# A change to a kernel

A Trainium2 kernel in raw Bass. Each change is traced through the code before it is run; then its result is given, and at the end why.

## The inputs

From the reference program:

~~~python
D_MODEL = 1024
BATCH = 1
SEQ = 256
DEPTH = 1
PLE_DIM = 256
CHUNK = 128
A_GROUPS = 8
A_GROUP_DIM = D_MODEL // A_GROUPS
A_WIDTH = A_GROUPS * A_GROUP_DIM
B_HEADS = 8
B_QK_DIM = 64
B_V_DIM = 2 * B_QK_DIM
B_QK_WIDTH = B_HEADS * 2 * B_QK_DIM
B_WIDTH = B_HEADS * B_V_DIM
Q_BLOCK = 128
ROPE_THETA = 10000.0
LN_EPS = 1e-5
RMS_EPS = 1e-5
DEEPNORM_ALPHA = (2 * DEPTH) ** 0.25
DEEPNORM_BETA = (8 * DEPTH) ** -0.25
IN_SIZES = (A_WIDTH, A_WIDTH, A_WIDTH, B_QK_WIDTH, B_QK_WIDTH, B_WIDTH, B_WIDTH, D_MODEL, D_MODEL)
IN_WIDTH = sum(IN_SIZES)
IN_OFFSETS = tuple(int(o) for o in np.cumsum(IN_SIZES)[:-1])
B_V_OFFSET = 3 * A_WIDTH + 2 * B_QK_WIDTH
MLA_HEADS = 8
MLA_Q_LORA = 256
MLA_KV_LORA = 128
MLA_NOPE = 64
MLA_ROPE = 32
MLA_V = 64
MLA_QK = MLA_NOPE + MLA_ROPE
MLA_WIDTH = MLA_HEADS * MLA_V
FOX_HEADS = 8
FOX_HEAD_DIM = 64
FOX_WIDTH = FOX_HEADS * FOX_HEAD_DIM
IN_COLS = MLA_Q_LORA + MLA_KV_LORA + MLA_ROPE + 3 * FOX_WIDTH + FOX_HEADS + 2 * D_MODEL
def setup_inputs(seed=0):
    out = dict(first_inputs(seed))
    for name, value in second_inputs(seed + 1).items():
        if name != "x":
            out[name + "_2"] = value
    return out
def setup_inputs(seed=0):
    import zlib
    import numpy as np
    out = dict(_drawn_inputs(seed))
    spreads = {}
    factors = {'a_ln_g': 5.131,
     'a_ln_b': 5.83,
     'a_b_s': 2.785,
     'b_lam_k1': 8.0,
     'b_lam_q2': 8.0,
     'b_subln_g': 6.486,
     'g_mix_norm_2': 3.579,
     'g_q_lat_2': 8.0,
     'g_kv_lat_2': 6.692,
     'g_final_2': 7.84,
     'g_ffn_norm_2': 2.908}
    for name, (base, spread) in spreads.items():
        noise = np.random.default_rng([zlib.crc32(name.encode()), seed]).standard_normal(out[name].shape)
        drawn = base * np.exp(spread * noise) if base else spread * noise
        out[name] = __import__('jax').numpy.asarray(drawn.astype(out[name].dtype))
    for name, factor in factors.items():
        out[name] = (out[name] * factor).astype(out[name].dtype)
    return out
~~~

## The kernel

This version passes the check below. Parts that the changes do not touch are left out, as marked.

~~~python
from contextlib import ExitStack
import concourse.bass as bass
from concourse import mybir
F32 = mybir.dt.float32
I32 = mybir.dt.int32
F32R = mybir.dt.float32r
ALU = mybir.AluOpType
ACT = mybir.ActivationFunctionType
AX = mybir.AxisListType
NS = 5
NH = 6
NE = 9
# ... lines 13 to 53 left out
def two_blocks(nc, D, out):
    ctx = ExitStack()
    with ctx:
        def sem(name):
            return ctx.enter_context(nc.semaphore(name))
        base = -(-nc.sbuf_base // 32) * 32
        ctx.enter_context(nc.sbuf_tensor("slab", [128, (nc.sbuf_usable_end - base) // 4 - 16], F32))
# ... lines 61 to 69 left out
        ident = place("ident", [128, 128])
        stri_at = pos[0]
        stri = place("stri", [128, 128])
        ones = place("ones", [128, 128])
# ... lines 74 to 96 left out
        L0 = place("L0", [128, 2, 8, 256], F32R)
# ... lines 98 to 152 left out
        PS = [ctx.enter_context(nc.psum_tensor(f"ps{i}", [128, 512], F32)) for i in range(8)]
# ... lines 154 to 213 left out
        for name in ("q0 q1 k0 k1 aln v0 v1 za0 za1 ua0 ua1 va0 va1 zb0 zb1 gb0 gb1 ga0 ga1 "
                     "pg0 pg1 ple ba0 ba1 bb0 bb1 ln wo0 wo1 c0 fq fk up fv g0 g1 g2 g3 of0 of1 "
                     "om0 om1 wp0 wp1").split():
# ... lines 217 to 236 left out
            elif name == "c0":
                for h in range(2):
                    add_weights("c0", D["w_lat_2"][h], 424)
        slot_sem = [sem(f"slot{j}") for j in range(NS)]
        slot_at, slot_n = [], [0] * NS
        for i, (_, parts) in enumerate(loads):
            slot_n[i % NS] += 16 * len(parts)
            slot_at.append(slot_n[i % NS])
        last_piece = {i: g for g, (i, *_) in enumerate(pieces)}
        order = [name for name in blocks]
        nloads, npieces = len(loads), len(pieces)
        BEHIND = (("bb0 bb1", 4), ("wo0 wo1", 4), ("c0", 4), ("om0 om1", 3), ("wp0 wp1", 4))
# ... lines 249 to 268 left out
        bank_of = {name: 2 * (n % 2) for n, name in enumerate(order)}
# ... lines 270 to 278 left out
        first_of = {name: pieces[blocks[name][0]][0] for name in ("g3", "wp0", "wp1")}
        early = {first_of["g3"]: "shared", first_of["wp0"] + 1: 0, first_of["wp1"]: 1}
# ... lines 281 to 348 left out
        SHARED = ("c0", "fq", "fk", "fv")
# ... lines 350 to 404 left out
        AFTER = {"v0": "qT", "za0": "kT", "ga0": "yaT", "ba0": "ybT"}
        for name in order:
# ... lines 407 to 420 left out
            if name in AFTER:
                aux_turn(AFTER[name], "va" if name in ("v0", "za0") else "v")
# ... lines 423 to 432 left out
            if name == "c0":
# ... lines 434 to 436 left out
            if name == "wp1":
# ... lines 438 to 495 left out
        def bank(name):
            return PS[bank_no[name]]
        def was_in_bank(name):
            return was_in[name]
        first_a, first_v = sem("first_a"), sem("first_v")
# ... lines 501 to 508 left out
        PAIR_TO = {"yaT": (L1, 0), "ybT": (L0, 0), "mT": (L1, 0), "hT": (L0, 0), "omT": (L1, 0), "ofT": (L1, 4),
                   "mT2": (L0, 0)}
        def pair_of(name, m, j0, q):
            L, k0 = PAIR_TO[name]
            return L[:, q, k0 + j0:k0 + j0 + 4, tok(m)]
        def stats_at(n):
            return 16 + 16 * (n % 3)
        consts = (
            (posi[:, :], D["pos"]), (invf[:, :], row("k_invf", 48)), (cols[:, :], D["cols"]), (brd[:, :], row("small", 456)),
            (ident[:, :], D["k_mats"][:, 0]), (mneg[:, :], D["k_mats"][:, 3]), (tri[:, :], D["k_mats"][:, 1]),
# ... lines 519 to 550 left out
        def ov_tensor(e):
# ... lines 552 to 554 left out
            with e.Fori(0, 64) as i:
                e.wait_ge(ov_w, i * 48 + 48)
                for m in range(2):
                    for w, o in ((wgk_, 0), (wuk_, 256)):
                        for k in range(8):
                            x = e.matmul(PS[m][:, o:o + 256], ht3[:, k, 128 * m:128 * m + 128], w[:, k],
# ... lines 561 to 563 left out
                for m in range(2):
                    for j in range(2):
                        x = e.transpose(PS[2][:, 256 * m + 128 * j:256 * m + 128 * j + 128],
                                        sh_[:, m, 256 + 128 * j:384 + 128 * j], ident[:, :])
                x.then_inc(ov_pe, 1)
                e.wait_ge(ov_act, i * 3 + 3)
                for m in range(2):
                    for c in range(2):
                        for j in range(2):
                            x = e.matmul(PS[4 + 2 * m + c][:, :],
# ... lines 574 to 577 left out
        def ov_scalar(e):
            e.wait_ge(comb, COMB)
            e.wait_ge(aux_v.sem, aux_v.n)
            with e.Fori(0, 64) as i:
                for m in range(2):
                    e.wait_ge(ov_pe, i * 4 + 2 + m)
                    e.activation(sh_[:, m, 0:256], PS[m][:, 0:256], ACT.Silu).then_inc(ov_act, 1)
                e.wait_ge(ov_pe, i * 4 + 4)
                e.activation(sh_[:, :, 512:768], PS[2][:, :].rearrange("p (m n) -> p m n", m=2), ACT.Copy)\
                 .then_inc(ov_act, 1)
            e.wait_ge(ov_bank, 16)
        def ov_vector(e):
            e.wait_ge(comb, COMB)
            e.wait_ge(aux_a.sem, aux_a.n)
            for m in range(2):
                for c in range(2):
                    e.tensor_copy(fb[:, m, half(c)], PS[4 + 2 * m + c][:, :]).then_inc(ov_bank, 1)
            e.wait_ge(ov_bank, 4)
            for n in range(4, 8):
                e.memset(PS[n][:, :], 0.0).then_inc(ov_bank, 1)
            with e.Fori(0, 64) as i:
                for m in range(2):
                    e.wait_ge(ov_act, i * 3 + 1 + m)
                    e.scalar_tensor_tensor(out=sh_[:, m, 256:512], in0=PS[m][:, 256:512],
# ... lines 602 to 604 left out
            for m in range(2):
                for c in range(2):
                    b = PS[4 + 2 * m + c]
                    e.tensor_tensor(b[:, :], b[:, :], gate[:, half(c)], ALU.mult).then_inc(ov_bank, 1)
            e.wait_ge(ov_bank, 12)
            for m in range(2):
                for c in range(2):
                    b = PS[4 + 2 * m + c]
# ... lines 613 to 616 left out
        def _(e):
# ... lines 618 to 713 left out
        def _(e):
# ... lines 715 to 748 left out
            w.wait_ge(pe_w, both(blocks["k0"][1]))
            quarter(0)
            quarter(1)
            for n in range(nq):
# ... lines 753 to 758 left out
                if n % 4 == 0 and in_turn[n // 4] == 4:
                    w.wait_ge(pe_w, both(blocks["c0"][-1]))
# ... lines 761 to 768 left out
            for u, pairs in enumerate(UNITS):
# ... lines 770 to 777 left out
                for r in range(2):
                    s = slice(64 * r, 64 * r + 64)
                    for i in pairs:
                        one = ident[s, 64 * r + 2 * i:64 * r + 2 * i + 2]
# ... lines 782 to 791 left out
        def _(e):
            w = Waits(e)
            def mm(o, l, r, start, stop):
                return e.matmul(o, l, r, start=start, stop=stop)
            def tr(o, i):
                n = i.shape[0]
                return e.transpose(o, i, ident[0:n, 0:n])
# ... lines 799 to 826 left out
            def spread_tokens(name, m, src, diag, ready):
                for j0 in (0, 4):
                    b = take((name, m, j0))
                    ready(m, j0)
                    for j in range(4):
                        x = mm(b[:, 128 * j:128 * j + 128], src(m, j0 + j), diag(m), True, True)
                    taken(x)
            def mod_sum(c):
# ... lines 835 to 839 left out
                if kind in (2, 5):
                    x = mm(b[:, :], ones[:, :], acc, True, True)
                elif kind in (0, 1):
                    for f in range(4):
                        x = mm(b[:, f:f + 1], acc[:, 128 * f:128 * f + 128], ones[:, 0:1], True, True)
                else:
                    both_halves = macc.rearrange("p h (k q) -> p (h k) q", k=4)
                    for k in range(8):
                        x = mm(b[:, k:k + 1], both_halves[:, k], ones[:, 0:1], True, True)
# ... lines 849 to 854 left out
            def project(lead, L, ready, at={}):
                for name in names_of[lead]:
                    for c in MOD_SUM.get(name, ()):
                        mod_sum(c)
                four = len(blocks[lead]) == 4
                for s, (_, halves) in enumerate(steps_of[lead]):
                    for g, m in halves:
                        w.wait_ge(hi, g + 1)
                        hi_g, lo_g = hi_of(g), pieces[g][3]
                        name, n = block_of[g]
                        o = PS[bank_of[name] + m][:, 0:pieces[g][2]]
                        if n == 0 and two_before[name]:
                            w.wait_ge(*evacuated(two_before[name], m))
                        for k in range(2):
                            kk = 2 * n + k
                            ready(m, kk)
                            mm(o, L[:, 0, kk, tok(m)], hi_g[:, k, :], kk == 0, False)
                            mm(o, L[:, 1, kk, tok(m)], hi_g[:, k, :], False, False)
                        w.wait_ge(lo, g + 1)
                        for k in range(2):
                            kk = 2 * n + k
                            x = mm(o, L[:, 0, kk, tok(m)], lo_g[:, k, :], False, kk == 2 * len(blocks[name]) - 1)
                        x.then_inc(pe_w, 1)
                    if s == 1 and four:
                        between(lead, 0)
                    if s in at:
                        at[s]()
                between(lead, 1 if four else 0)
            def scores(names, q, k, n):
                w.wait_ge(masks_set, 1)
                banks = [take(names[u]) for u in range(2)]
                for b in banks:
                    mm(b[:, 0:256], identr[:, :], mnegr[:, :], True, False)
                for j, (qt, kt) in enumerate(((0, 0), (1, 1), (1, 0))):
                    for u, b in enumerate(banks):
                        x = mm(b[:, 128 * j:128 * j + 128], q(u)[:, tok(qt)], k(u)[:, tok(kt)], j == 2, j >= 1)
                        if j == 2:
                            taken(x)
            def weigh(b, n, v, d):
                c = len(v)
                for qt in range(2):
                    for u in range(c):
                        o = b[:, (qt * c + u) * d:(qt * c + u) * d + d]
                        a = att[:, n % 2, 384 * u:384 * u + 384]
                        for kt in range(qt + 1):
                            j = 0 if qt == 0 else 2 - kt
                            x = mm(o, a[:, 128 * j:128 * j + 128], v[u](kt), kt == 0, kt == qt)
                taken(x)
            def head(s):
                if 1 <= s < 9:
                    b = take(("t", s - 1))
                    w.wait_ge(prob, s)
                    for j in range(3):
                        x = tr(b[:, 128 * j:128 * j + 128], ex[:, (s - 1) % 3, 0, 128 * j:128 * j + 128])
                    taken(x)
                if s >= 2:
                    b = take(("o", s - 2))
                    wait_read(("t", s - 2))
                    w.wait_ge(*evacuated("v1", 1))
                    weigh(b, s - 2, [lambda kt: VV[:, kt, 128 * (s - 2):128 * (s - 2) + 128]], 128)
                if s < 8:
                    wait_turned("qT")
                    wait_turned("kT")
                    scores([("s", s, u) for u in range(2)], lambda u: QTF[64 * u:64 * u + 64, s, :],
                           lambda u: KTF[64 * u:64 * u + 64, s, :], s)
            def pair(n0, s, width, v):
                n = n0 + s
                if 1 <= s < 5:
                    wait_read(("s2", n - 1, 1))
                    for u in range(2):
                        b = take(("t2", n - 1, u))
                        for j in range(3):
                            x = tr(b[:, 128 * j:128 * j + 128], ex[:, (n - 1) % 3, u, 128 * j:128 * j + 128])
                        taken(x)
                if s >= 2:
                    b = take(("o2", n - 2))
                    wait_read(("t2", n - 2, 0), ("t2", n - 2, 1))
                    if n0:
                        wait_read(("kv", 1, 0), ("kv", 1, 1))
                    else:
                        w.wait_ge(*evacuated("fv", 0))
                        w.wait_ge(*evacuated("fv", 1))
                    weigh(b, n - 2, [lambda kt, u=u: v[:, kt, 64 * (2 * (s - 2) + u):64 * (2 * (s - 2) + u) + 64]
                                     for u in range(2)], 64)
                if s < 4:
                    wait_turned("qm" if n0 else "qf")
                    wait_turned("km" if n0 else "kf")
                    scores([("s2", n, u) for u in range(2)], lambda u: QM[0:width, 2 * s + u, :],
                           lambda u: KMT[0:width, 2 * s + u, :], n)
            def x_ready(m, kk):
                w.wait_ge(x_lo, kk // 2 + 1)
            def l_ready(name):
                return lambda m, kk: w.wait_ge(*read((name, m, 4 * (kk // 4))))
            def h_ready(m, kk):
                w.wait_ge(h_lo, 2 * m + kk // 4 + 1)
# ... lines 950 to 956 stand in the diff
                project(name, L0, x_ready)
            turn("kT", lambda m, j: ROT[:, m, 128 * j:128 * j + 128], lambda m, j0: w.wait_ge(roped, 4))
            for name in ("za1", "ua0", "ua1", "va0", "va1", "zb0", "zb1", "gb0"):
                project(name, L0, x_ready)
            for m in range(2):
                for c in range(2):
                    b = take(("sa", m, c))
                    w.wait_ge(ws_set, 1)
                    w.wait_ge(va_n, 2)
                    for j in range(4):
                        g = 4 * c + j
                        x = mm(b[:, 128 * j:128 * j + 128], wsT[:, g, :], VA[:, m, 128 * g:128 * g + 128], True, True)
                    taken(x)
            for name in ("gb1", "ga0"):
                project(name, L0, x_ready)
            turn("yaT", lambda m, j: UA[:, m, 128 * j:128 * j + 128], lambda m, j0: w.wait_ge(ya_set, 2))
            for name in ("ga1", "pg0", "pg1"):
                project(name, L0, x_ready)
            for name in ("ple0", "ple1"):
                project(name, pL, lambda m, kk: w.wait_ge(p_lo, 1))
            project("ba0", L1, l_ready("yaT"))
            turn("ybT", lambda m, j: OO[:, m, 128 * j:128 * j + 128], lambda m, j0: w.wait_ge(yb_set, m + 1))
            project("ba1", L1, l_ready("yaT"))
            def merged_turn(m):
                turn_tokens("mT", m, lambda m, j: GA[:, m, 128 * j:128 * j + 128],
                            lambda m, j0: w.wait_ge(merged, 2 * m + j0 // 4 + 1))
            def h_turn(m):
                spread_tokens("hT", m, lambda m, j: R[:, m, 128 * j:128 * j + 128], DIAG, lambda m, j0: w.wait_ge(xn_set, m + 1))
            project("bb0", L0, l_ready("ybT"), {9: lambda: merged_turn(0)})
            project("wo0", L1, l_ready("mT"), {1: lambda: merged_turn(1)})
# ... lines 987 to 994 stand in the diff
            for m in range(2):
                b = take(("lT", m))
                w.wait_ge(lat_set, 1)
                for j in range(3):
                    x = tr(b[:, 128 * j:128 * j + 128], PR[:, m, 128 * j:128 * j + 128])
                taken(x)
            b = take("F")
            w.wait_ge(lf_set, 1)
            mm(b[:, 0:8], tri[:, :], FZ[:, 0:8], True, True)
            mm(b[:, 8:16], tri[:, :], FZ[:, 8:16], True, False)
            taken(mm(b[:, 8:16], ones[:, :], FZ[:, 0:8], False, True))
            def latents_up():
                wait_read(("lT", 0), ("lT", 1))
                for c in range(2):
                    for m in range(2):
                        b = take(("qu", c, m))
                        w.wait_ge(up_in, 32)
                        for k in range(2):
                            x = mm(b[:, 0:384], LT[:, k, tok(m)], wq_up[:, k, 384 * c:384 * c + 384], k == 0, k == 1)
                        taken(x)
                for c in range(2):
                    for m in range(2):
                        b = take(("kv", c, m))
                        taken(mm(b[:, :], LT[:, 2, tok(m)], wkv_up[:, half(c)], True, True))
            def middle():
                latents_up()
                fox_turns()
            def fox_turns():
                turn("qf", lambda m, j: heads(FQ, m, 66)[:, j, :], lambda m, j0: w.wait_ge(fx_set, 1), width=66)
                turn("kf", lambda m, j: heads(FK, m, 66)[:, j, :], lambda m, j0: w.wait_ge(fx_set, 2), width=66)
            project("fv", L0, h_ready, {1: middle})
            for name in ("g0", "g1"):
                project(name, L0, h_ready)
            turn("qm", lambda m, j: QU[:, m, 96 * j:96 * j + 96], lambda m, j0: w.wait_ge(roped2, 2), width=96)
            turn("km", lambda m, j: KM[:, m, 96 * j:96 * j + 96], lambda m, j0: w.wait_ge(roped2, 4), width=96)
            project("g2", L0, h_ready)
            turn("ofT", lambda m, j: mla_o[:, m, 128 * j:128 * j + 128], lambda m, j0: wait_read(("o2", 3)), (0,))
            project("g3", L0, h_ready)
            for name in ("of0", "of1"):
                project(name, L1[:, :, 4:8, :], l_ready("ofT"))
            turn("omT", lambda m, j: mla_o[:, m, 128 * j:128 * j + 128], lambda m, j0: wait_read(("o2", 7)), (0,))
            def merged_turn2(m):
                turn_tokens("mT2", m, lambda m, j: GB2[:, m, 128 * j:128 * j + 128],
                            lambda m, j0: w.wait_ge(merged2, 2 * m + j0 // 4 + 1))
            project("om0", L1, l_ready("omT"), {4: lambda: merged_turn2(0)})
            wrg = w_shared.rearrange("p (k n) -> p k n", k=8)
            wsd = w_sd.rearrange("p (k n) -> p k n", k=2)
            def h3_turn(m):
                w.wait_ge(*evacuated("wp0", m))
                w.wait_ge(*evacuated("wp1", m))
                turn_tokens("h3T", m, lambda m, j: xp[:, m, :].rearrange("p (f k) -> p k f", k=8)[:, j, :],
                            lambda m, j0: w.wait_ge(xp_set, m + 1))
            def route(b, m, ks):
                w.wait_ge(shared_in, 16)
                for k in ks:
                    if k % 4 < 2:
                        w.wait_ge(first_a if k > 3 else first_v, m + 1)
                    else:
                        wait_read(("h3T", m, 4 * (k // 4)))
                    x = mm(b[:, 256 * m:256 * m + 256], ht3[:, k, tok(m)], wrg[:, k, :], k == 4, k == 3)
                return x
            def shared_rest(b, m, ks):
                w.wait_ge(shb_in, 16)
                for k in ks:
                    x = mm(b[:, 0:320], ht3[:, k, tok(m)], shb[:, k, :], k == 0, k == 7)
                return x
            def h3_back(m):
                turn_tokens("h3", m, lambda m, j: ht3[:, j, tok(m)], lambda m, j0: wait_read(("h3T", m, j0)))
            project("wp0", L0, l_ready("mT2"), {1: lambda: merged_turn2(1), 10: lambda: h3_turn(0)})
            for c in MOD_SUM["end"]:
# ... lines 1065 to 1070 stand in the diff
            taken(route(br, 1, (4, 5, 6, 7, 0, 1, 2, 3)))
            h3_back(1)
            taken(shared_rest(take(("sh", 0)), 0, range(8)))
            b1 = take(("sh", 1))
            shared_rest(b1, 1, (0,))
            b = take("rank")
            w.wait_ge(sel_set, 1)
            mm(b[:, 0:128], stri[:, :], SEL.rearrange("p m e -> p (m e)"), True, True)
            taken(mm(b[:, 128:256], ones[:, :], SEL.rearrange("p m e -> p (m e)"), True, True))
            taken(shared_rest(b1, 1, range(1, 8)))
            def turn_shared():
                b = take("sT")
                for m in range(2):
                    wait_read(("sh", m))
                    for j in range(2):
                        x = tr(b[:, 256 * m + 128 * j:256 * m + 128 * j + 128], sh_[:, m, 128 * j:128 * j + 128])
                taken(x)
            def turn_ranks():
                b = take("rT")
                w.wait_ge(rk_set, 2)
                for m in range(2):
                    x = tr(b[:, tok(m)], rkz[:, m].rearrange("p r e -> p (r e)"))
                taken(x)
            def turn_gates():
                b = take("gT")
                w.wait_ge(gt_set, 2)
                for m in range(2):
                    x = tr(b[:, tok(m)], gtt[:, m].rearrange("p r e -> p (r e)"))
                taken(x)
            def gather(g, ks=range(8)):
                for k in ks:
                    b = take(("g", g, k))
                    for m in range(2):
                        wait_read(("h3", m, 4 * (k // 4)))
                        w.wait_ge(pick, 2 * g + m + 1)
                        flat_ = b[:, :]
                        o = bass.AP(flat_.tensor, flat_.offset + 32 * m,
                                    [list(flat_.ap[0]), [256 + 32 - 64 * m, 2], [64, 4], [1, 32]])
                        for q in range(2):
                            x = mm(o, h3hl[:, q, m, 128 * k:128 * k + 128],
                                   pp[m].rearrange("p (h e c) -> p h e c", h=2, e=4), q == 0, q == 1)
                    taken(x)
            def turn_p(u):
                b = take(("p", u))
                wait_read("rT", "gT")
                w.wait_ge(two_set, u + 1)
                if len(UNITS[u]) == 1:
                    taken(mm(b[:, :], two[u % 2][:, 0, :], rgt[:, :, :].rearrange("p a t -> p (a t)"), True, True))
                else:
                    for m in range(2):
                        x = mm(b[:, 256 * m:256 * m + 256], two[u % 2][:, m, :], rgt[:, :, tok(m)], True, True)
                    taken(x)
            def gate_up(i):
                b = take(("gu", i))
                s = 128 * (i % 4)
                for n, o in (("g", 0), ("u", 256)):
                    w.wait_ge(*here2((n, i)))
                    for k in range(8):
                        wait_read(("g", i // 4, k))
                        for q in range(2):
                            x = mm(b[64 * q:64 * q + 64, o:o + 256], xe[:, k, s + 64 * q:s + 64 * q + 64],
                                   slot2((n, i))[:, 2048 * q + 256 * k:2048 * q + 256 * k + 256], k == 0, k == 7)
                    taken(x)
            def onto(n, l, r, stop, opened=False, start=False):
                return e.matmul(PS[n][:, :], l, r, start=start, stop=stop, skip_group_check=not opened)
            def combine(i, m):
                u = unit_of[i]
                wait_read(("p", u), ("d", i, 0), ("d", i, 1))
                if i == 0:
                    wait_turned("h3")
                    wait_read("router", *(("g", 0, k) for k in range(4, 8)), *aux_names[aux_dense - 4:aux_dense],
                              *(("mod", k) for k in MOD_SUM["end"]))
                if i == NG:
                    w.wait_ge(banks_v, 4)
                for c in range(2):
                    for q in range(2):
                        x = onto(4 + 2 * m + c, ppt[:, u % 4, tok(m)], y_of(i)[:, q, half(c)], i >= NG - 1 and q == 1,
                                 i < NG, i == 0 and q == 0)
                x.then_inc(comb, 1)
            def combine_unit(u):
# ... lines 1151 to 1178 left out
            def down(i):
                wait_read(("h", i))
                hT = hb if i == NP - 1 else hh[:, 2, :]
                for c in range(2):
# ... lines 1183 to 1186 left out
                    for j in range(2):
                        for q in range(2):
                            a = 2048 * c + 1024 * q + 512 * j
                            x = mm(b[64 * q:64 * q + 64, :], hT[:, 128 * j + 64 * q:128 * j + 64 * q + 64],
# ... lines 1191 to 1242 left out
        def _(e):
# ... lines 1244 to 1251 left out
            def keep(name, dst, f, pre=None):
                for m in range(2):
                    if (name, m) in ev_a.at:
# ... lines 1255 to 1257 left out
                        act(dst(m), PS[bank_of[name] + m][:, 0:pieces[blocks[name][0]][2]], f).then_inc(ev_a.sem, 1)
            def set_up():
# ... lines 1260 to 1270 left out
                for t, (base_, n2) in enumerate(((0, 64), (4, 32))):
                    for _ in range(10):
# ... lines 1273 to 1277 left out
            def layer_norm():
                w.wait_ge(vln_v, 1)
                act(st[:, 68:70], st[:, 68:70], ACT.Sqrt).then_inc(vln_a, 1)
                for _ in range(4):
                    yield
            def head_norm():
# ... lines 1284 to 1291 left out
                for _ in range(7):
# ... lines 1293 to 1331 left out
            def project(name, dst=None, f=ACT.Copy, pre=None, at={}):
                four = len(blocks[name]) == 4
                for n, (t, _) in enumerate(steps_of[name]):
                    for g in ready_with[t]:
                        i, view, *_ = pieces[g]
                        if g < 4:
                            w.wait_ge(xt_in[g], 16)
                            act(L0[:, 0, 2 * g:2 * g + 2, :], XTF[:, 2 * g:2 * g + 2, :], ACT.Copy).then_inc(x_hi, 1)
                        w.wait_ge(*((halves_in[i], 16) if g in (0, 2) else (slot_sem[i % NS], slot_at[i])))
                        if g >= NH:
                            w.wait_ge(pe_w, both(g - NH))
                        act(hi_of(g), view, ACT.Copy).then_inc(hi, 1)
                        if g > 3:
                            side.step(STEPS)
                    if n == 1 and four:
                        for h in HEADS_IN.get(name, ()):
                            weights_of_head(h)
                        for n0, q in pairs_in(name, 0):
                            weights_of_pair(n0, q)
                    if n == 2 and four:
                        for h in HEADS_IN.get(name, ()):
                            probs_of_head(h)
                        for n0, q in pairs_in(name, 0):
                            probs_of_pair(n0, q)
                    if n in at:
                        at[n]()
                if dst:
                    keep(name, dst, f, pre)
                for n0, q in pairs_in(name, 1 if four else 0):
                    weights_of_pair(n0, q)
                    probs_of_pair(n0, q)
# ... lines 1363 to 1378 left out
            act(st[:, 255:256], ones[:, 0:1], ACT.Copy)
            job = side.add(set_up())
            project("q0", into(RAW, 0))
            project("q1", into(RAW, 1))
            side.finish(job)
            w.wait_ge(x_lo, 4)
            project("k0", into(KRAW, 0))
            project("k1", into(KRAW, 1))
            project("v0", into(VV, 0))
# ... lines 1388 to 1442 left out
            def first_rows():
                rounded("mT", tokens=(1,))
                act(st[:, 255:256], ones[:, 0:1], ACT.Sqrt)
# ... lines 1446 to 1459 left out
            project("c0", lambda m: PR[:, m, :])
# ... lines 1461 to 1463 left out
            def fox(name, buf):
                project(name)
                done(name, 1)
                act(heads(buf, 1, 66)[:, :, 0:64], PS[bank_of[name] + 1][:, :].rearrange("p (h d) -> p h d", d=64),
# ... lines 1468 to 1515 left out
            def second_turned():
                rounded("mT2", tokens=(1,))
                act(st[:, 255:256], ones[:, 0:1], ACT.Sqrt)
            project("wp0", at={2: second_turned, 3: lambda: square2(0, 0)})
# ... lines 1520 to 1529 left out
            act(st[:, 255:256], ones[:, 0:1], ACT.Sigmoid)
# ... lines 1531 to 1608 left out
            act(st[:, 255:256], ident[:, 0:1], ACT.Sqrt)
            def square3(c, m):
                w.wait_ge(comb, 2 * NU - 2 + 2 * c + m + 1)
                act(junk[:, m, half(c)], PS[4 + 2 * m + c][:, :], ACT.Square,
# ... lines 1613 to 1633 left out
        def _(e):
# ... lines 1635 to 1696 left out
            def set_up():
# ... lines 1698 to 1715 left out
                e.tensor_copy(identr[:, :], ident[:, :])
# ... lines 1717 to 1848 left out
            def project(name, evac=None, at={}, aside=0, passes=False):
                for q in names_of[name]:
                    for c in MOD_SUM.get(q, ()):
                        mod_sum(c)
                four = len(blocks[name]) == 4
                for n, (t, _) in enumerate(steps_of[name]):
                    for g in ready_with[t]:
                        if g < 4:
                            s = slice(2 * g, 2 * g + 2)
                            w.wait_ge(x_hi, g + 1)
                            tt(L0[:, 1, s, :], XTF[:, s, :], L0[:, 0, s, :].bitcast(F32), ALU.subtract).then_inc(x_lo, 1)
                        w.wait_ge(hi, g + 1)
                        tt(pieces[g][3], pieces[g][1], hi_of(g).bitcast(F32), ALU.subtract).then_inc(lo, 1)
                        if g > 3 and not aside and not passes:
                            side.step(STEPS)
                    if n == 0 and passes:
                        side.step(1)
                    if n == 1 and four:
                        for h in HEADS_IN.get(name, ()):
                            maxes_of_head(h)
                        between(name, 0)
                    if n and aside:
                        side.step(aside)
                    if n == 3 and four:
                        for h in HEADS_IN.get(name, ()):
                            probs_of_head(h)
                        if passes:
                            side.step(1)
                    if n in at:
                        at[n]()
                if evac:
                    for m in range(2):
                        evac(m, PS[bank_of[name] + m][:, :])
                between(name, 1 if four else 0)
# ... lines 1883 to 1942 left out
            e.memset(ones[:, :], 1.0).then_inc(ones_set, 1)
            job = side.add(set_up())
            project("q0")
            project("q1")
            side.finish(job)
            job = side.add(rope_all(RAW, 2, "q", None))
            project("k0")
            project("k1")
            side.finish(job)
            project("v0")
# ... lines 1953 to 2021 left out
            def bb(m, *cs_):
                for c in cs_:
                    branch(f"bb{c}", c, GB, f"gb{c}", GA, merged)(m, PS[bank_of[f"bb{c}"] + m][:, :])
# ... lines 2025 to 2030 left out
            def wo(c, m):
# ... lines 2032 to 2034 left out
                e.scalar_tensor_tensor(out=o, in0=PS[bank_of[f"wo{c}"] + m][:, :], scalar=1.0, in1=o, op0=ALU.mult,
# ... lines 2036 to 2066 left out
            def diagonal(m):
# ... lines 2068 to 2070 left out
                tsc(DIAG(m), ident[:, :], st[:, 70 + m:71 + m], None, ALU.mult, None).then_inc(xn_set, 1)
# ... lines 2072 to 2114 left out
            def pr_evac(m, b):
                if m == 0:
                    done("c0", 0)
                    e.tensor_copy(PR[:, 0, :], b[:, 0:424]).then_inc(ev_v.sem, 1)
            project("c0", pr_evac)
            for m in range(2):
                w.wait_ge(*evacuated("c0", m))
# ... lines 2122 to 2223 left out
            def om(m, *cs_):
                for c in cs_:
                    branch(f"om{c}", c, GA2, f"g{c}", GB2, merged2)(m, PS[bank_of[f"om{c}"] + m][:, :])
# ... lines 2227 to 2229 left out
            def wp(c, m):
                o, s = R[:, m, half(c)], B(2)[:, m, half(c)]
                done(f"wp{c}", m)
                tt(s, PS[bank_of[f"wp{c}"] + m][:, :], GATES[:, 0, half(c)], ALU.mult).then_inc(ev_v.sem, 1)
# ... lines 2234 to 2254 left out
            project("wp0", at={2: lambda: completed("mT2", tokens=(1,)), 3: lambda: wp(0, 0)})
# ... lines 2256 to 2426 left out
            def banks_with_gate_and_rows():
                w.wait_ge(gate_in, 16)
                w.wait_ge(comb, combined(unit_of[NG] - 1))
                for m in range(2):
                    for c in range(2):
                        mine(tt(bt[:, c, :], PS[4 + 2 * m + c][:, :], gate[:, half(c)], ALU.mult))
                    wait_mine()
                    for c in range(2):
                        x = tt(PS[4 + 2 * m + c][:, :], bt[:, c, :], R[:, m, half(c)], ALU.add)
# ... lines 2436 to 2463 left out
            for m in range(2):
                w.wait_ge(fin_a, m + 1)
                tt(fb[:, m, half(0)], PS[4 + 2 * m][:, :], gfin[:, half(0)], ALU.mult).then_inc(fin_v, 1)
# ... lines 2467 to 2469 left out
            for m in range(2):
# ... lines 2471 to 2474 left out
                stt(fb[:, m, half(1)], PS[5 + 2 * m][:, :], st[:, 70 + m:71 + m], gfin[:, half(1)], ALU.mult, ALU.mult)\
# ... lines 2476 to 2481 left out
    I = {k: np.asarray(v) for k, v in inputs.items()}
# ... lines 2483 to 2549 left out
~~~

## The check

Each version is built for the chip and then run in the instruction-level simulator with its race detector on. The run must end, and the outputs must be finite and agree with the reference within bounds. A version can fail by a data race, a semaphore race, a deadlock, NaN or inf, wrong values, a read of memory that it has not written, or a refusal by the build. The simulator fills memory that was never written with NaN and refuses most reads of bytes that still belong to an earlier tile. The race detector takes semaphore waits and drains, with what follows from them, as order. Queue order serves between TensorE's matmuls and transposes, except in the row-tile case below; on another engine it does not order a compute instruction's write after an earlier compute instruction's read, whatever the distance. It also counts as data races, when nothing orders them, two engines on one PSUM bank and 32-partition quadrant, reads included; two matmuls from different row tiles of one tiling mode into one bank and quadrant; and two Pool instructions in which different Q7 cores both read or both write the same 16 partitions, the cores being counted from each operand's start partition. A wait on an engine's compute instruction covers its earlier compute instructions. Most reads of SBUF or PSUM bytes last written under another tensor's name are refused, padding included.

## Change 1, to the kernel above

~~~diff
--- before.py
+++ after.py
@@ -950,7 +950,11 @@
             w.wait_ge(ones_set, 1)
             for n in range(WARM):
                 mm(PS[7][:, 0:128], ones[:, :], ones[:, :], True, True)
-            for name in ("q0", "q1", "k0", "k1", "v0"):
+            def keep_going(b, n):
+                for _ in range(n):
+                    mm(b[:, 0:128], ones[:, :], ones[:, :], True, True)
+            project("q0", L0, x_ready, {1: lambda: keep_going(PS[7], 8)})
+            for name in ("q1", "k0", "k1", "v0"):
                 project(name, L0, x_ready)
             turn("qT", lambda m, j: ROT[:, m, 128 * j:128 * j + 128], lambda m, j0: w.wait_ge(roped, 2))
             for name in ("v1", "za0"):
@@ -987,8 +991,7 @@
             mod_sum(9)
             h_turn(0)
             w.wait_ge(*evacuated(two_before["c0"], 0))
-            for n in range(6):
-                mm(PS[bank_of["c0"]][:, 0:128], ident[:, :], ident[:, :], True, True)
+            keep_going(PS[bank_of["c0"]], 14)
             project("c0", L0, h_ready, {2: lambda: h_turn(1)})
             project("fq", L0, h_ready)
             project("fk", L0, h_ready)
@@ -1065,6 +1068,7 @@
                 mod_sum(c)
             br = take("router")
             route(br, 0, (4, 5, 6, 7))
+            keep_going(PS[bank_of["wp0"]], 8)
             h3_turn(1)
             route(br, 0, (0, 1, 2, 3))
             h3_back(0)
~~~

### Trace

1. The diff, hunk by hunk.
 - Hunk 1 defines `keep_going(b, n)`, which issues n matmuls `mm(b[:, 0:128], ones, ones, True, True)`. `q0` leaves the loop and is projected with `{1: lambda: keep_going(PS[7], 8)}`. Bank 7, columns 0:128.
 - Hunk 2 replaces six `ident` matmuls into `PS[bank_of["c0"]]` by 14 `ones` matmuls, same bank and columns.
 - Hunk 3 adds `keep_going(PS[bank_of["wp0"]], 8)` between `route(br, 0, (4, 5, 6, 7))` and `h3_turn(1)`. The bank is 0 or 2, since `bank_of` is `2 * (n % 2)`. No semaphore is added anywhere.

2. Operands of `keep_going`. `ones` is [128,128] F32 in SBUF, and the output is 128 fp32 columns, 512 bytes of one 2 KiB bank. Who writes `ones` first? `e.memset(ones[:, :], 1.0).then_inc(ones_set, 1)`, and `w.wait_ge(ones_set, 1)` stands above the warm-up. Later matmuls for "F" and "rank" still read `ones` as ones, so it is intact at hunks 2 and 3. The operands are legal and full-size, so no row tiles arise.

3. Hunk 1, bank 7. Could another engine be reading it? The warm-up loop wrote `PS[7][:, 0:128]` just before, and nothing evacuates that. In `project`, at s = 0 there is no callback; at s = 1 `between(lead, 0)` runs if `four`, then `at[1]()` issues 8 matmuls; later steps issue none. The q0 accumulators are `PS[bank_of["q0"] + m]`, banks 0 and 1 for n = 0, so their open groups are not in bank 7. The first printed turn, `qT`, comes after v0. Whether `MOD_SUM` has an entry for q0 is in lines left out; no printed line puts a live tile in bank 7 here. A later taker starts with `True`. No fault found.

4. Hunk 2. `w.wait_ge(*evacuated(two_before["c0"], 0))` precedes, so the earlier occupant of the m = 0 bank has been read. All 14 writes then go to the bank the old six used, and c0's first matmul has `kk == 0`, a start flag, which per the Trainium skill's PSUM page clears the written bits of the bank and overwrites. The dummy 128.0 values vanish for the columns written, 0:424. This closes.

5. Hunk 3, does it damage `br`? `route(br, 0, (4..7))` leaves an open group: start at k == 4, stop at k == 3 later. A `start=True` in the same bank would clear its bits. `combine` at i == 0 lists `"router"` among the reads awaited before writing `PS[4 + 2 * m + c]`, which points to banks 4 to 7 for the router. Bank 0 or 2 is apart from it.

6. Hunk 3, who else holds `PS[bank_of["wp0"]]`? wp0's m = 0 product was read by `wp(0, 0)`, and `h3_turn(0)` at step 10 waited for it: `w.wait_ge(*evacuated("wp0", m))` and `w.wait_ge(*evacuated("wp1", m))`. Why does a transpose of `xp` wait for both? Its data wait is already `xp_set, m + 1`. The two waits name exactly two banks, `bank_of["wp0"] + m` and `bank_of["wp1"] + m`, and `turn_tokens("h3T", m, ...)` needs two banks, for j0 = 0 and 4. So the projection banks appear to be handed to h3T: for m = 0, `("h3T", 0, 0)` in wp0's bank and `("h3T", 0, 4)` in wp1's. The assignment table itself is left out.

7. Is `("h3T", 0, 0)` read before the new matmuls? Trace `route(br, 0, (4,5,6,7))`: k = 4 and 5 have k % 4 = 0, 1 and k > 3, so `first_a >= 1`; k = 6 and 7 wait `("h3T", 0, 4)`. No wait for `first_v` or `("h3T", 0, 0)` occurs. Those come in `route(br, 0, (0,1,2,3))`, after `keep_going` and `h3_turn(1)`. Before the change, nothing wrote that bank in between; `h3_turn(1)` waits for the m = 1 evacuations.

8. The consequence. With h3T(0,0) there, TensorE writes columns 0:128 of a bank while the engine behind `first_v` may still read it. The PSUM page states that a TensorE write with another engine's read in one bank and quadrant collides, and must be semaphore-guarded by bank. No semaphore guards it; the 128.0 values could also enter `ht3`.

9. Weighing. Hunks 1 and 2 close on the printed lines. Hunk 3 rests on an inferred bank, strongly suggested by the paired waits; if the order of the two banks were reversed, `wait_read(("h3T", 0, 4))` would cover it. The forecast is an unordered access to wp0's bank, a data race, ahead of wrong values.

Verdict before the run: it fails with a data race (chance of passing: 38 in 100).

### Result

The version failed with a data race.

~~~text
PsumBankConflict: PSUM bank conflict (core 0): PE WRITE(ps0) and the earlier DVE READ(ps0) both use PSUM bank 0, partitions 0-31, and nothing orders them: the earlier instruction is DVE instruction #630 and engine PE is only synchronized with DVE instructions through #628.
Prior Instruction I-8762 : DVE TensorScalarPtr out=[dt.float32@ht3_91_set+256:[[2048, 128], [1, 128]]] in=[dt.float32@ps0_set+128:[[512, 128], [1, 128]], dt.float32@st_55_set+121:[[256, 128], [1, 1]], dt.float32@modcol_56_set+17:[[32, 128], [1, 1]]] op0=AluOpType.mult reverse0=False op1=AluOpType.add reverse1=False apply_transpose=False is_tensor_scalar_addr=False is_scalar_tensor_tensor=False is_tensor_tensor_scan=False negate_second_output=False  update:S[first_v]++1
Current Instruction I-4144 :  PE Matmult out=[dt.float32@ps0_set:[[512, 128], [1, 128]]] in=[dt.float32@ones_51_set:[[128, 128], [1, 128]], dt.float32@ones_51_set:[[128, 128], [1, 128]]] start_tensor_calc=True stop_tensor_calc=True tile_size=(128, 128) tile_position=(0, 0) 
~~~

## Trying a fix

Steps 6 to 8 found it. The PE write is `keep_going(PS[bank_of["wp0"]], 8)` into `ps0`; DVE #630, which updates `first_v`, reads `ps0` from column 128 into `ht3`, while PE is synchronized only through #628. A repair needs a bank whose readers are already awaited there.

~~~diff
--- before.py
+++ after.py
@@ -1069,5 +1069,5 @@
             br = take("router")
             route(br, 0, (4, 5, 6, 7))
-            keep_going(PS[bank_of["wp0"]], 8)
+            keep_going(PS[bank_of["wp1"]], 8)
             h3_turn(1)
             route(br, 0, (0, 1, 2, 3))
~~~

The banks alternate between 0 and 2, so `wp1` should give bank 2. `h3_turn(0)` awaited `evacuated("wp1", 0)`, and `route` for k = 6 and 7 awaited the read of `("h3T", 0, 4)`, likely that bank's tile. No new wait means no new deadlock. The risk is the left-out bank table: another live tile in bank 2, or a second engine reading it. Hunks 1 and 2 may still hide a fault, though their banks look free. Chance of passing: 86 in 100.

The patched version passed the check.

The run confirms that the write to `ps0` was the fault; the patch cures it by another bank, with no added wait, and gives up nothing of the change. It was not run on a chip. That bank 2 held `("h3T", 0, 4)` remains a guess at the left-out table. "A repair needs a bank" is too strong: a wait for the read of `("h3T", 0, 0)` would also order the write. Hunks 1 and 2 were not tested alone.

## Why change 1 failed

The deciding rule is on the Trainium skill's PSUM page: a TensorE write that meets a VectorE read in one bank and quadrant raises an error, whichever columns each touches, and colliding reads mostly return wrong data. Before the change, the only PE writes to other tiles between the two `route` calls for token half 0 were those of `h3_turn(1)`, whose waits name the m = 1 banks; that they go there is inferred from those waits. An overlap would harm a chip too (not run).

The trace in hindsight. The forecast was right. Steps 6 to 8 decided it and hold: the paired `evacuated` waits pointed to the wp0 bank as home of h3T(0,0), and the waits of the first `route` were listed correctly. The run confirms the wp0 half of the assignment; the home of h3T(0,4) stays inferred, but the order of banks left open in step 9 is excluded. Step 5 inferred the router's bank from `combine`. Step 3 rested partly on left-out lines for bank 7; the run of the patched version, which keeps hunks 1 and 2, settles that doubt for the simulator. The wrong values named in step 8 as a further effect did not show, since the failing run reported the race; the patched version moves that write.

To carry over. When filler matmuls are added to a PSUM bank, find the bank's latest occupant on every path and check that the waits already issued on TensorE cover every engine's reads of that occupant, rather than only those of a sibling tile; if they do not, add a wait or use another bank.
